# A change to a kernel

A Trainium2 kernel in raw Bass. Each change is traced through the code before it is run; then its result is given, and at the end why.

## The inputs

From the reference program:

~~~python
D_MODEL = 1024
BATCH = 1
SEQ = 256
DEPTH = 2
DEC_BATCH = 8
DEC_SEQ = 8
PAST_LEN = 2048
PAGE_SIZE = 128
N_EVEN = (DEPTH + 1) // 2
N_ODD = DEPTH // 2
RET_HEADS = 4
RET_DK = D_MODEL // 8
RET_DV = D_MODEL // 8
ML_HEADS = 4
ML_DK = D_MODEL // 8
ML_DV = D_MODEL // 8
ML_CONV = 4
HG_HEADS = 8
HG_DK = D_MODEL // 8
HG_DV = D_MODEL // 8
D_FF = 2816
N_EXPERTS = 8
TOP_K = 2
D_FF_EXPERT = 2816
RET_CHUNK = 128
ML_CHUNK = 128
HG_CHUNK = 16
ROPE_BASE = 10000.0
EPS = 1e-6
FORGET_BIAS_LO = 3.0
FORGET_BIAS_HI = 6.0
RET_W = RET_HEADS * RET_DV
ML_W = ML_HEADS * ML_DV
HG_W = HG_HEADS * HG_DV
AB_SPLITS = (RET_HEADS * RET_DK, RET_HEADS * RET_DK, RET_W, RET_W,
             ML_HEADS * ML_DK, ML_HEADS * ML_DK, ML_W, ML_W, ML_HEADS, ML_HEADS)
AB_IN = sum(AB_SPLITS)
C_SPLITS = (HG_HEADS * HG_DK, HG_HEADS * HG_DK, HG_W, HG_W)
C_IN = sum(C_SPLITS)
kernel_name = 'hybrid_retnet_mlstm_hgrn2_moe_step'
~~~

The reference program's inputs, by name, type and shape:

~~~text
x_prompt: float32 [1, 256, 1024]
x_sample: float32 [8, 8, 1024]
state_ret: float32 [1, 8, 4, 128, 128]
state_mlstm_c: float32 [1, 8, 4, 128, 128]
state_mlstm_n: float32 [1, 8, 4, 128]
state_mlstm_m: float32 [1, 8, 4]
state_conv: float32 [1, 8, 3, 1024]
state_hgrn: float32 [1, 8, 8, 128, 128]
ln_mix: float32 [2, 1024]
ln_ffn: float32 [2, 1024]
ln_final: float32 [1024]
w_in_ab: float32 [1, 1024, 4104]
b_gates_ab: float32 [1, 8]
conv_w_ab: float32 [1, 4, 1024]
conv_b_ab: float32 [1, 1024]
ret_gn: float32 [1, 512]
ml_gn: float32 [1, 512]
w_out_ab: float32 [1, 1024, 1024]
w_in_c: float32 [1, 1024, 4096]
hg_lower: float32 [2, 1024]
hg_gn: float32 [1, 1024]
w_out_c: float32 [1, 1024, 1024]
w_ffn_gate: float32 [1, 1024, 2816]
w_ffn_up: float32 [1, 1024, 2816]
w_ffn_down: float32 [1, 2816, 1024]
w_router: float32 [1, 1024, 8]
b_router: float32 [1, 8]
w_moe_gate: float32 [1, 8, 1024, 2816]
w_moe_up: float32 [1, 8, 1024, 2816]
w_moe_down: float32 [1, 8, 2816, 1024]
~~~

## The kernel

This version passes the check below. Parts that the changes do not touch are left out, as marked.

~~~python
import math
from contextlib import ExitStack
import numpy as np
import concourse.bass as bass
from concourse import mybir
F32 = mybir.dt.float32
I32 = mybir.dt.int32
F32R = mybir.dt.float32r
ALU = mybir.AluOpType
ACT = mybir.ActivationFunctionType
AX = mybir.AxisListType
P = 128
D = 1024
KD = D // P
# ... lines 15 to 149 left out
def trunk_kernel(nc, A, O):
    with ExitStack() as ctx:
# ... lines 152 to 154 left out
        def S(name):
            if name not in sems:
                sems[name] = ctx.enter_context(nc.semaphore(name))
            return sems[name]
# ... lines 159 to 194 left out
        Q = region(0, KD, NT)
        K = region(2560, KD, NT)
# ... lines 197 to 214 left out
        LV = [[region(18176 + (2 * s + i) * 4 * NT, 4, NT) for i in range(2)] for s in range(2)]
# ... lines 216 to 367 left out
        def halves(X, j):
            m = 1 << j
            if j >= 3:
                w = X[:, :, 0:TP]
                if j == 7:
                    return w[:, :, 0:P], w[:, :, P:TP], w[:, :, P - 1:P]
                w = w.rearrange("p h (n m) -> p h n m", m=2 * m)
                return w[:, :, :, 0:m], w[:, :, :, m:2 * m], w[:, :, :, m - 1:m]
            w = X.rearrange("p h (n m) -> p (h n) m", m=2 * m)
            return w[:, :, 0:m], w[:, :, m:2 * m], w[:, :, m - 1:m]
        block = ctx.enter_context(nc.Block())
        @block.tensor
        def _(pe):
# ... lines 381 to 553 left out
            def scores(u):
                b = open_bank("dve")
                mm(b[:, 0:TP], K[:, u, 0:P], Q[:, u, 0:TP], start=True, stop=True)
                mm(b[:, TP:TP + P], K[:, u, P:TP], Q[:, u, P:TP], start=True, stop=True)
                ins = mm(b[0:SMP, 384:448], K[:, u, TP:NT], Q[:, u, TP:NT], start=True, stop=True)
                close_bank("dve", ins, ("sc", 0, u))
            def turn_keys(layer, u):
                b = open_bank("act")
                for i, (t0, tn) in enumerate(BLK):
                    ins = nc.tensor.transpose(b[0:tn, i * P:(i + 1) * P], K[:, u, t0:t0 + tn], ident)
# ... lines 564 to 699 left out
                elif name == "center":
                    center(u)
                elif name == "var":
                    head_variances("hn0", u)
                elif name == "mix":
                    head_scale("hn0", u)
                elif name == "conv_out":
                    conv_rows()
                elif name == "n_out":
                    pe.wait_ge(S("n_out"), 1)
                    b = open_bank("act")
                    ins = nc.tensor.transpose(b[0:36, 0:P], NOUT, ident)
                    close_bank("act", ins, "n_out")
            head_variances("hn0", 1)
            def projection_out(kind, src, heads):
                out = {"oab": "mix0_h", "oc": "mix1_h"}[kind]
                w = need_unit(kind, 0, 0)
                b = [open_bank("dve", j) for j in range(2)]
                for k in range(KD):
                    if k == HEADS[1][0]:
                        for u in HEADS[1]:
                            head_scale(heads, u)
                    pe.wait_ge(S(out), k + 1)
                    for j in range(2):
                        ins = product3(b[j][:, 0:NT], [x[:, k, j * P:(j + 1) * P] for x in w], [x[:, k, :] for x in src],
                                       k == 0, k == KD - 1)
                        if k == KD - 1:
                            close_bank("dve", ins, (kind, j))
                used_unit((kind, 0, 0), "dve", (kind, 1))
                for k in range(2, KD):
                    if k % 2 == 0:
                        w = need_unit(kind, k // 4, k % 4 // 2)
                    gemm_tile(w, k % 2 * P, src, "dve", (kind, k), KD)
                    if k % 2:
                        used_unit((kind, k // 4, k % 4 // 2), "dve", (kind, k))
            part.update(act="tail_act", dve="tail_dve")
            projection_out("oab", HA, "hn0")
            HF = (HH_F, HL_F)
            for f in range(FT):
                key = ("ffn", f // 2, f % 2)
                w = need_unit(*key)
                gemm_tile(w, 0, HF, "dve", ("fg", f), KD, "n1_h" if f == 0 else None)
                if f == 0:
                    mean_squares("n1")
                gemm_tile(w, P, HF, "dve", ("fu", f), KD)
                used_unit(key, "dve", ("fu", f))
            for m in range(KD):
                b = open_bank("dve")
                for half in range(2):
                    w = need_unit("fd", m, half)
                    for q in range(FT // 2):
                        k = FT // 2 * half + q
                        if m == 0:
                            pe.wait_ge(S("ff_ready"), k + 1)
                        ins = product3(b[:, 0:NT], [x[:, q, :] for x in w], [x[:, k, :] for x in (FTH, FTL)],
                                       k == 0, k == FT - 1)
                    if half == 0:
                        ins.then_inc(S("fd_half_used"), 1)
                        unit_read[place[("fd", m, 0)]] = (S("fd_half_used"), m + 1)
                close_bank("dve", ins, ("fd", m))
                used_unit(("fd", m, 1), "dve", ("fd", m))
            HC = (HH, HL_C)
            def same_scores(s):
                pe.wait_ge(S("hgrn_k"), 4 * s + 4)
                if s == 0:
                    pe.wait_ge(S("q_silu"), 4)
                else:
                    pe.wait_ge(S("q_silu"), 5)
                for h in range(4 * s, 4 * s + 4, 2):
                    b = open_bank("dve")
                    for j in range(2):
                        for i in range(2):
                            at = slice(i * P, (i + 1) * P)
                            ins = mm(b[:, (2 * j + i) * P:(2 * j + i + 1) * P], K[:, h + j, at], Q[:, h + j, at],
                                     start=True, stop=True)
                    close_bank("dve", ins, ("diag", h))
                b = open_bank("dve")
                for h in range(4):
                    ins = mm(b[0:SMP, h * SMP:(h + 1) * SMP], K[:, 4 * s + h, TP:NT], Q[:, 4 * s + h, TP:NT],
                             start=True, stop=True)
# ... lines 780 to 786 stand in the diff
                        ins = mm(b[:, h * P:(h + 1) * P], L[:, h, 0:P], L[:, h, P:TP], start=True, stop=True)
                    close_bank("dve", ins, ("lv", s, j))
                    return
                for h in range(0, 4, 2):
                    b = open_bank("dve")
                    for q in range(2):
                        for i in range(2):
                            at = slice(i * P, (i + 1) * P)
                            ins = mm(b[:, (2 * q + i) * P:(2 * q + i + 1) * P], L[:, h + q, at], L[:, h + q, at],
                                     start=True, stop=True)
                    close_bank("dve", ins, ("lv", s, j, h) if h == 0 or j < 3 else ("lv", s, j))
                if j < 3:
                    b = open_bank("dve")
                    for h in range(4):
                        ins = mm(b[0:SMP, h * SMP:(h + 1) * SMP], L[:, h, TP:NT], L[:, h, TP:NT], start=True, stop=True)
                    close_bank("dve", ins, ("lv", s, j))
            part.update(tile="tail_dve")
            for n, (name, u) in enumerate(C_STEPS):
                if name in C_GROUP:
                    key = ("c", C_GROUP[name] + u // 4, u % 4 // 2)
                    tile = tile_parts(need_unit(*key), u % 2 * P, HC, "tile", ("c", name, u), KD,
                                      "n2_h" if (name, u) == ("f", 0) else None)
                    def tile_done(key=key, name=("c", name, u)):
                        if name[2] % 2:
                            used_unit(key, "dve", name)
                    if with_next(C_STEPS, n, ("out",)):
                        open_tile.append((tile, tile_done))
                    else:
                        for _ in tile:
                            pass
                        tile_done()
                elif name == "varc":
                    head_variances("hn1", u)
                elif name == "mixc":
                    head_scale("hn1", u)
                elif name == "ms":
                    mean_squares("n2")
                elif name == "rt":
                    token_roots("n2")
                elif name == "v":
                    key = ("c", 4 + u // 6, u // 3 % 2)
                    token_block(need_unit(*key), HC, key, ("V", 1, u // 6), u % 3)
                elif name in ("la", "lb"):
                    if u == 0:
                        same_scores("ab".index(name[1]))
                    else:
                        level_scores("ab".index(name[1]), 8 - u)
                elif name == "turn":
                    pe.wait_ge(S("hgrn_kend"), u // 4 + 1)
                    turn_keys(1, u)
                elif name == "out":
                    after_empty(pe, (("V", 1, u // 4), u % 4 // 2, 2))
                    piece_along(outputs(1, u, PH[:, u, :], lambda: after_empty(pe, ("lv", u // 4, 0)), Q[:, u, TP:NT]))
                elif name == "state":
                    after_empty(pe, (("V", 1, u // 4), u % 4 // 2, 2))
                    state_prompt(1, u)
                    piece_along(state_samples(1, u))
            head_variances("hn1", 1)
            projection_out("oc", (HH, HL_O), "hn1")
            pe.wait_ge(S("router_in"), 32)
            b = open_bank("dve")
            for k in range(KD):
                if k == 4:
                    mean_squares("n3")
                pe.wait_ge(S("n3_value"), k + 1)
                ins = mm(b[0:NE, 0:NT], wrt[:, k, :], U_R[:, k, :], start=(k == 0), stop=(k == KD - 1))
                if k < CREDIT:
                    ins.then_inc(S("unit_used"), 1)
            close_bank("dve", ins, "logit_rows")
            token_roots("n3")
            pe.wait_ge(S("logits_ready"), 1)
            b = open_bank("dve")
            for i, (t0, tn) in enumerate(BLK):
                ins = nc.tensor.transpose(b[0:tn, i * NE:(i + 1) * NE], LGT[:, t0:t0 + tn], ident[0:NE, 0:NE])
            close_bank("dve", ins, "logits")
            for i, (t0, tn) in enumerate(BLK):
                for g in range(2):
                    b = open_bank("act")
                    for k in range(4):
                        ins = nc.tensor.transpose(b[0:tn, k * P:(k + 1) * P], U_R[:, 4 * g + k, t0:t0 + tn], ident)
# ... lines 867 to 903 left out
            def expert_round(it, last):
# ... lines 905 to 921 left out
                def turn(c):
# ... lines 923 to 942 left out
                for p, (kind, c, q) in enumerate(UNITS):
# ... lines 944 to 960 left out
                    if p in after_turn:
                        turn(after_turn[p])
# ... lines 963 to 1068 left out
        def _(act):
# ... lines 1070 to 1140 left out
            def conv_silu(k):
                act.wait_ge(S("conv_sum"), k + 1)
                dst = (Q if k < 4 else K)[:, H4 + k % 4, :]
# ... lines 1144 to 1223 left out
            for name, u in AB_STEPS:
                if name in ("rq", "rk"):
                    split_dense()
                    for h in range(4):
                        if h == 3:
                            split_dense()
                        free(fn((Q, K)[GROUP[name]][:, h, :], take(("ab", GROUP[name], h))[:, 0:NT], ACT.Copy))
# ... lines 1231 to 1303 left out
            def level_exps(s, j):
                act.wait_ge(S(f"level_diff{s}"), 8 - j)
                L = LV[s][j % 2]
                cols = slice(0, TP) if j >= 3 else slice(0, NT)
                fn(L[:, :, cols], L[:, :, cols], ACT.Exp).then_inc(S(f"level_exp{s}"), 1)
            for name, u in C_STEPS:
                if name in ("f", "q") and u < 4:
                    after_empty(act, ("c", name, u))
                    if name == "f":
                        fn(K[:, u, :], K[:, u, :], ACT.Sigmoid).then_inc(S("f_sigmoid"), 1)
                    else:
                        fn(Q[:, u, :], Q[:, u, :], ACT.Silu).then_inc(S("q_silu"), 1)
# ... lines 1316 to 1321 left out
                elif name == "sig":
                    after_empty(act, ("c", "f", 7))
                    fn(K[:, 4:8, :], K[:, 4:8, :], ACT.Sigmoid).then_inc(S("f_sigmoid"), 1)
                elif name == "ln":
                    act.wait_ge(S("hgrn_k"), 4 * u + 4)
                    fn(LV[u][1][:, :, :], LV[u][1][:, :, :], ACT.Ln).then_inc(S("forget_ln"), 1)
                elif name == "silu":
                    after_empty(act, ("c", "q", 7))
                    fn(Q[:, 4:8, :], Q[:, 4:8, :], ACT.Silu).then_inc(S("q_silu"), 1)
# ... lines 1331 to 1336 left out
                elif name == "xend":
                    act.wait_ge(S("end_diff"), u + 1)
                    at = slice(4 * u, 4 * u + 4)
                    fn(LV[u][1][:, :, :], LV[u][1][:, :, :], ACT.Exp).then_inc(S("end_exp"), 1)
                    fn(ES[:, at, :], CUM[:, at, TP:NT], ACT.Exp).then_inc(S("end_exp"), 1)
                elif name == "turn":
# ... lines 1343 to 1444 left out
        def _(dve):
# ... lines 1446 to 1557 left out
            def rope(r):
                X4 = (Q, K)[r][:, 0:H4, :]
# ... lines 1560 to 1589 left out
            def ret_score(u):
                v.tensor_tensor(QE[:, u % 2, :], Q[:, u, TP:NT], qdec[:, u, :], ALU.mult).then_inc(S("qe0"), 1)
# ... lines 1592 to 1596 left out
            def mlstm_score(u):
# ... lines 1598 to 1600 left out
                v.tensor_tensor(QE[:, u % 2, :], Q[:, u, TP:NT], WPS[:, u % 2, :], ALU.mult).then_inc(S("qe0"), 1)
# ... lines 1602 to 1708 left out
                        if tag == "hn1":
                            dve.wait_ge(S("gated1"), u + 1)
                        else:
                            after_empty(dve, ("cen", u))
                        scaled_head(src, tag, u)
                    low(out, u, src, lo)
            def projected_out(kind, tag, row, dst, lo=None, hi=None):
                for k in range(KD):
                    add_to_x((kind, k), k)
                    after_empty(dve, (kind, k))
                    gained(tag, row, k, dst)
                    if k > 0 and lo is not None:
                        low(tag, k - 1, dst, lo, hi)
                    if k > 1:
                        add_squares(tag, k - 1)
                    if k % 2:
                        split_dense()
                if lo is not None:
                    low(tag, KD - 1, dst, lo, hi)
                    add_squares(tag, KD - 1)
                scale_of(tag)
            bound = prm[:, PRM["hg_lower"]:PRM["hg_lower"] + 16].rearrange("p (a b) -> p a b", b=8)
            step(v.tensor_tensor(LBT[:, 2, :], bound[:, 0, :], bound[:, 1, :], ALU.max))
            v.tensor_tensor(LBT[:, 0, :], bound[:, 0, :], LBT[:, 2, :], ALU.subtract)
            v.tensor_tensor(LBT[:, 1, :], bound[:, 1, :], LBT[:, 2, :], ALU.subtract).then_inc(S("lb_max"), 1)
            mix(OR, "hn0", "mix0", HL_A)
            dve.wait_ge(S("lb_exp"), 1)
            step(v.tensor_tensor(LBT[:, 2, :], LBT[:, 0, :], LBT[:, 1, :], ALU.add))
            step(v.reciprocal(LBT[:, 2, :], LBT[:, 2, :]))
            step(v.tensor_tensor(LB, LBT[:, 1, :], LBT[:, 2, :], ALU.mult))
            step(v.tensor_scalar(OMLB, LB, -1.0, 1.0, ALU.mult, ALU.add))
            dve.wait_ge(S("stores"), 16 * 6)
            projected_out("oab", "n1", 0, U_F, HL_F, HH_F)
            for f in range(FT + 1):
                if f < FT:
                    b = take(("fg", f))
                    free(v.tensor_tensor(SG[:, f % NSG, :], b[:, 0:NT], rsq[:, :], ALU.mult))
                if f == FT // 2:
                    v.memset(PH[SMP:P, :, 384:448], 0.0)
                    for i in range(NST):
                        dve.wait_ge(S(f"state_out_{i}"), 16 * len(range(i, KD, NST)))
                if f > 0:
                    dve.wait_ge(S("ff_hi"), f)
                    v.tensor_tensor(FTL[:, f - 1, :], SG[:, (f - 1) % NSG, :], FTH[:, f - 1, :].bitcast(F32),
                                    ALU.subtract).then_inc(S("ff_ready"), 1)
                if f < FT:
                    split_dense()
                    b = take(("fu", f))
                    dve.wait_ge(S("ff_silu"), f + 1)
                    free(v.tensor_tensor(SG[:, f % NSG, :], SG[:, f % NSG, :], b[:, 0:NT], ALU.mult))
            for k in range(KD):
                split_dense()
                b = take(("fd", k))
                free(v.tensor_tensor(SG[:, k % NSG, :], b[:, 0:NT], rsq[:, :], ALU.mult))
                after_empty(dve, ("fd", k))
                v.tensor_tensor(xT[:, k, :], xT[:, k, :], SG[:, k % NSG, :], ALU.add).then_inc(S("fd_added"), 1)
                dve.wait_ge(S("fd_added"), k + 1)
                gained("n2", 8, k, U_C)
                if k > 0:
                    low("n2", k - 1, U_C, HL_C)
                if k > 1:
                    add_squares("n2", k - 1)
                split_dense()
            low("n2", KD - 1, U_C, HL_C)
            add_squares("n2", KD - 1)
            scale_of("n2")
            def forget(h):
                s, i = h // 4, h % 4
                dve.wait_ge(S("f_sigmoid"), h + 1 if s == 0 else 5)
                v.tensor_scalar(LV[s][1][:, i, :], K[:, h, :], OMLB[:, h:h + 1], LB[:, h:h + 1], ALU.mult,
                                ALU.add).then_inc(S("forget"), 1)
                dve.wait_ge(S("forget"), h + 1)
                v.tensor_scalar(K[:, h, :], LV[s][1][:, i, :], -1.0, 1.0, ALU.mult, ALU.add).then_inc(S("hgrn_k"), 1)
            def of_half(X, s, j):
                return halves(X[:, 4 * s:4 * s + 4, :], j)
            def level_differences(s, j):
                ls, lt, _ = halves(LV[s][j % 2], j)
                cs, ct, ref = of_half(CUM, s, j)
                v.tensor_tensor(lt, ct, ref.to_broadcast(list(ct.shape)), ALU.subtract)
                v.tensor_tensor(ls, ref.to_broadcast(list(cs.shape)), cs, ALU.subtract).then_inc(S(f"level_diff{s}"), 1)
# ... lines 1789 to 1796 stand in the diff
                    b = take(("lv", s, j))
                    free(v.tensor_copy(PH[:, 4 * s:4 * s + 4, P:TP], b[:, :].rearrange("p (h n) -> p h n", n=P)))
                    return
                after_empty(dve, ("lv", s, j + 1) if j < 6 else ("diag", s, "s"))
                mask = level[:, j, :].bitcast(mybir.dt.uint32).unsqueeze(1).to_broadcast([P, 2, P])
                for h in range(0, 4, 2):
                    b = take(("lv", s, j, h) if h == 0 or j < 3 else ("lv", s, j))
                    for q in range(2):
                        both = PH[:, 4 * s + h + q, 0:384].rearrange("p (i n) -> p i n", n=P)[:, 0:3:2, :]
                        ins = v.copy_predicated(both, mask, b[:, 2 * q * P:2 * (q + 1) * P].rearrange("p (i n) -> p i n", n=P))
                    free(ins)
                if j < 3:
                    b = take(("lv", s, j))
                    mask = level[0:SMP, j, 0:SMP].bitcast(mybir.dt.uint32).unsqueeze(1).to_broadcast([SMP, 4, SMP])
                    free(v.copy_predicated(PH[0:SMP, 4 * s:4 * s + 4, 384:448], mask,
                                           b[0:SMP, 0:4 * SMP].rearrange("p (h n) -> p h n", n=SMP)))
            def same_scores(s):
                for h in range(4 * s, 4 * s + 4, 2):
                    b = take(("diag", h))
                    for q in range(2):
                        both = PH[:, h + q, 0:384].rearrange("p (i n) -> p i n", n=P)[:, 0:3:2, :]
                        ins = v.tensor_tensor(both, b[:, 2 * q * P:2 * (q + 1) * P].rearrange("p (i n) -> p i n", n=P),
                                              ident.unsqueeze(1).to_broadcast([P, 2, P]), ALU.mult)
                    free(ins)
                b = take(("diag", s, "s"))
                free(v.tensor_tensor(PH[0:SMP, 4 * s:4 * s + 4, 384:448],
                                     b[0:SMP, 0:4 * SMP].rearrange("p (h n) -> p h n", n=SMP),
                                     ident[0:SMP, 0:SMP].unsqueeze(1).to_broadcast([SMP, 4, SMP]), ALU.mult))
            for name, u in C_STEPS:
                if name in C_GROUP:
                    b = take(("c", name, u))
                    if name == "g" and u < 4:
                        after_fill(dve, ("lv", 0, 0))
                    dst = {"f": K, "q": Q, "g": GC}[name]
                    free(v.tensor_tensor(dst[:, u, :], b[:, 0:NT], rsq[:, :], ALU.mult))
                elif name == "wl":
                    split_dense()
                elif name == "v":
                    after_empty(dve, ("n2", "rt"))
                    c, half, i = u // 6, u // 3 % 2, u % 3
                    tn, at = BLK[i][1], 512 * c + 256 * half
                    b = take((("V", 1, c), half, i))
                    free(v.tensor_scalar(V[0:tn, i, at:at + 256], b[0:tn, 0:256], RTOK[0:tn, i:i + 1], None, ALU.mult))
                elif name == "forget":
                    forget(u)
                elif name == "scan":
                    if u == 0:
                        pad_values()
                    dve.wait_ge(S("forget_ln"), u + 1)
                    for h in range(4):
                        ins = v.tensor_tensor_scan(CUM[:, 4 * u + h, :], C("reset"), LV[u][1][:, h, :], 0.0, ALU.mult, ALU.add)
                    step(ins)
                    level_differences(u, 7)
                elif name in ("pa", "pb"):
                    s = "ab".index(name[1])
                    dve.wait_ge(S("q_silu"), 4 + s)
                    level_products(s, 7 - u)
                elif name in ("da", "db"):
                    s = "ab".index(name[1])
                    if u > 1:
                        after_fill(dve, ("lv", s, 9 - u))
                    level_differences(s, 7 - u)
                elif name in ("la", "lb"):
                    s = "ab".index(name[1])
                    if u == 0:
                        same_scores(s)
                    else:
                        level_scores(s, 8 - u)
                elif name == "end":
                    at = slice(4 * u, 4 * u + 4)
                    end = LV[u][1]
                    after_fill(dve, ("lv", u, 1))
                    v.tensor_tensor(end[:, :, 0:TP], CUM[:, at, TP - 1:TP].to_broadcast([P, 4, TP]), CUM[:, at, 0:TP],
                                    ALU.subtract)
                    cs = CUM[:, at, TP:NT].rearrange("p h (b t) -> p h b t", t=TS)
                    v.tensor_tensor(end[:, :, TP:NT].rearrange("p h (b t) -> p h b t", t=TS),
                                    cs[:, :, :, TS - 1:TS].to_broadcast([P, 4, NB, TS]), cs,
                                    ALU.subtract).then_inc(S("end_diff"), 1)
                elif name == "kend":
                    at = slice(4 * u, 4 * u + 4)
                    dve.wait_ge(S("end_exp"), 2 * u + 2)
                    v.tensor_tensor(K[:, at, :], K[:, at, :], LV[u][1][:, :, :], ALU.mult).then_inc(S("hgrn_kend"), 1)
                    v.tensor_tensor(Q[:, at, TP:NT], Q[:, at, TP:NT], ES[:, at, :], ALU.mult).then_inc(S("qe1"), 1)
                elif name == "state":
                    dec = ES[:, u, :].rearrange("p (b t) -> p b t", t=TS)[:, :, TS - 1]
                    new_states(1, u, lambda q: dec[:, q:q + 1])
                elif name == "rootc":
                    head_reciprocals("hn1", u)
                elif name == "mixc":
                    dve.wait_ge(S("gated1"), u + 1)
                    scaled_head(OH, "hn1", u)
                elif name == "gate":
                    dve.wait_ge(S("hn1_squares"), u + 1)
                    dve.wait_ge(S("g_silu"), u // 4 + 1)
                    v.scalar_tensor_tensor(out=OH[:, u, :], in0=OH[:, u, :], scalar=prow("hg_gn", u), in1=GC[:, u, :],
                                           op0=ALU.mult, op1=ALU.mult).then_inc(S("gated1"), 1)
            after_fill(dve, ("lv", 1, 0))
            mix(OH, "hn1", "mix1", HL_O)
            v.memset(HN[SMP:P, 2, :], 0.0)
            v.memset(ONE[SMP:P, 2, :], 0.0)
            projected_out("oc", "n3", 8, U_R)
            b = take("logit_rows")
            dve.wait_ge(S("router_in"), 32)
            free(v.tensor_tensor(LGT, b[0:NE, 0:NT], rsq[0:NE, :], ALU.mult))
            after_empty(dve, "logit_rows")
            v.tensor_scalar(LGT, LGT, brt[:, 0:1], None, ALU.add).then_inc(S("logits_ready"), 1)
            step(v.memset(LG[:, :, :], 0.0))
            b = take("logits")
            v.tensor_copy(LG[:, 0:2, :], b[:, 0:16].rearrange("p (i e) -> p i e", e=NE))
            free(v.tensor_copy(LG[0:SMP, 2, :], b[0:SMP, 16:24]))
            after_empty(dve, "logits")
            c1 = CMP[:, :, :].rearrange("p i (e f) -> p (i e) f", f=NE)
            c2 = CM2[:, :, :].rearrange("p i (e f) -> p (i e) f", f=NE)
            for i in range(3):
                other = LG[:, i, :].unsqueeze(1).to_broadcast([P, NE, NE])
                me = LG[:, i, :].unsqueeze(2).to_broadcast([P, NE, NE])
                v.tensor_tensor(c1[:, i * NE:(i + 1) * NE, :], other, me, ALU.is_gt)
                v.tensor_tensor(c2[:, i * NE:(i + 1) * NE, :], other, me, ALU.is_equal)
            v.reduce_max(V1[:, :], LG[:, :, :], AX.X)
            step(v.memset(RND[:, :], 0.0))
            step(v.tensor_tensor(CM2[:, :, :], CM2[:, :, :], C("tie").unsqueeze(1).to_broadcast([P, 3, 64]), ALU.mult))
            step(v.tensor_tensor(CMP[:, :, :], CMP[:, :, :], CM2[:, :, :], ALU.add))
            step(v.tensor_reduce(SELM[:, :, :].rearrange("p i e -> p (i e)"), c1, AX.X, ALU.add))
            v.tensor_scalar(SELM[:, :, :], SELM[:, :, :], 1.5, None, ALU.is_lt).then_inc(S("chosen"), 1)
            v.tensor_tensor(GATE[:, :, :], LG[:, :, :], V1[:, :].unsqueeze(2).to_broadcast([P, 3, NE]),
                            ALU.subtract).then_inc(S("router_diff"), 1)
            step(v.memset(RANK[:, :, :], 0.0))
            b = take("ranks")
            v.tensor_copy(RANK[:, 0:2, :], b[:, 0:2 * NE].rearrange("p (i e) -> p i e", e=NE))
            v.tensor_copy(RANK[0:SMP, 2, :], b[0:SMP, 2 * NE:3 * NE])
            free(v.reduce_max(RND[:, 0:1], b[:, 24:32], AX.X))
            after_empty(dve, "ranks")
            for i, (t0, tn) in enumerate(BLK):
                v.tensor_scalar(ONE[0:tn, i, :], C("slot", tn), RANK[0:tn, i, 0:1], SELM[0:tn, i, 0:1], ALU.is_equal,
                                ALU.mult).then_inc(S("first_slots"), 1)
            over = float((NE - 1) * CAP)
            v.tensor_scalar(ROW1[:, :, :], RANK[:, :, :], CAP - 0.5, over, ALU.is_gt, ALU.mult)
            v.tensor_scalar(ROW2[:, :, :], RANK[:, :, :], 2 * CAP - 0.5, over, ALU.is_gt, ALU.mult)
            base = C("rowbase").rearrange("p (i e) -> p i e", e=NE)
            dve.wait_ge(S("first_slots"), 3)
            step(v.tensor_tensor(RANK[:, :, :], RANK[:, :, :], base, ALU.add))
            step(v.tensor_tensor(ROW1[:, :, :], ROW1[:, :, :], ROW2[:, :, :], ALU.add))
            step(v.scalar_tensor_tensor(out=RANK[:, :, :], in0=RANK[:, :, :], scalar=1.0, in1=ROW1[:, :, :], op0=ALU.add,
                                        op1=ALU.add))
            dve.wait_ge(S("chosen"), 1)
            step(v.tensor_tensor(RANK[:, :, :], RANK[:, :, :], SELM[:, :, :], ALU.mult))
            v.reduce_max(ROW_OF[:, 0, :], RANK[:, :, :], AX.X)
            step(v.tensor_reduce(ROW_OF[:, 1, :], RANK[:, :, :], AX.X, ALU.add))
            step(v.tensor_tensor(ROW_OF[:, 1, :], ROW_OF[:, 1, :], ROW_OF[:, 0, :], ALU.subtract))
            v.tensor_scalar(IDX[:, :, :], ROW_OF[:, :, :], CAP - 1.0, None, ALU.add).then_inc(S("rows_known"), 1)
            v.tensor_scalar(RND[:, 1:2], RND[:, 0:1], CAP + 0.5, 8.0, ALU.is_gt, ALU.mult).then_inc(S("y_free"), 1)
            step(v.tensor_scalar(RND[:, 2:3], RND[:, 0:1], 2 * CAP + 0.5, 8.0, ALU.is_gt, ALU.mult))
            step(v.tensor_tensor(RND[:, 3:4], RND[:, 1:2], RND[:, 2:3], ALU.add))
            step(v.tensor_scalar(NIT[0:1, 1:2], RND[0:1, 3:4], float(NE - 1), None, ALU.add))
            v.tensor_scalar(NIT[0:1, 0:1], RND[0:1, 3:4], float(NE), None, ALU.add).then_inc(S("rounds_known"), 1)
            def split_low(hi, p):
                s, w = STAGE_OF[p], SLOT_OF[p]
                dve.wait_ge(S("unit_hi"), hi)
                n = unit_size(p)
                v.tensor_tensor(WL[w][:, 0:n], STAGE[:, s, 0:n], WH[w][:, 0:n].bitcast(F32), ALU.subtract).then_inc(
                    S("unit_split"), 1)
            def tokens_low(k, g, first):
                dve.wait_ge(S("xg_high"), k + g + 1)
                hi, lo = [X[:, 4 * g:4 * g + 4, :].rearrange("p k n -> p (k n)") for X in (XGH, XGL)]
# ... lines 1961 to 2038 left out
                step(v.reciprocal(SS[0:tn, i:i + 1], SS[0:tn, i:i + 1]))
                v.scalar_tensor_tensor(out=YN[0:tn, i, :], in0=XA[0:tn, i, :], scalar=SS[0:tn, i:i + 1], in1=GAIN[0:tn],
                                       op0=ALU.mult, op1=ALU.mult).then_inc(S("y_rows"), 1)
            for i, (t0, tn) in enumerate(BLK):
                dve.wait_ge(S("x_rows"), i + 1)
                dve.wait_ge(S("half_sum"), i + 4)
                for g in range(2):
                    at = slice(g * 512, (g + 1) * 512)
                    ins = v.tensor_tensor(XA[0:tn, i, at], XA[0:tn, i, at], banks[(0, 2, 6)[i] + g][0:tn, :], ALU.add)
                ins.then_inc(S("sum_rows"), 1)
                if i == 0:
                    dve.wait_ge(S("gain_in"), 16)
                else:
                    scaled(i - 1, P)
            scaled(2, SMP)
        @block.gpsimd
        def _(pool):
            g = nc.gpsimd
            g.memset(XC[:, :, 0:3], 0.0).then_inc(S("history_zero"), 1)
            g.memset(ZERO[:, :], 0.0).then_inc(S("zero"), 1)
            g.memset(WGH[:, :, :].bitcast(F32), 0.0).then_inc(S("zero"), 1)
            g.memset(WGL[:, :, :].bitcast(F32), 0.0).then_inc(S("zero"), 1)
            def src_of(layer, u):
                if layer:
                    return A["state_hgrn"][0, :, u]
                return A["state_ret"][0, :, u] if u < H4 else A["state_mlstm_c"][0, :, u - H4]
            def dst_of(layer, u):
                if layer:
                    return O["hg_s"][0, :, u]
                return O["ret_s"][0, :, u] if u < H4 else O["mc_s"][0, :, u - H4]
            def load_state(layer, u):
                pool.dma_start(ST[:, u % NST], src_of(layer, u).rearrange("b k v -> k b v")).then_inc(
                    S(f"state_in_{layer}_{u % NST}"), 16)
            def store_state(layer, u):
                after_empty(pool, ("ss", layer, u, 1))
                pool.dma_start(dst_of(layer, u).rearrange("b k v -> k b v"), ST[:, u % NST]).then_inc(
                    S(f"state_out_{u % NST}"), 16)
            def spread(layer, u):
                if u >= 1:
                    after_fill(pool, ("ss", layer, u - 1, 1))
                v1 = V[0:SMP, 2, u * DH:(u + 1) * DH].unsqueeze(1).to_broadcast([SMP, NB // 2, DH])
                m = C("hmask", SMP).unsqueeze(2).to_broadcast([SMP, NB // 2, DH])
                g.tensor_tensor(VX[0:SMP], v1, m, ALU.mult).then_inc(S(f"vx{layer}"), 1)
            pool.dma_start(gbias[:, :], A["b_gates_ab"][0].rearrange("(r h) -> h r", r=2),
                          allow_slow_non_contiguous=True).then_inc(S("rows_in"), 16)
            pool.dma_start(mrow[:, :], A["state_mlstm_m"][0].rearrange("b h -> h b"),
                          allow_slow_non_contiguous=True).then_inc(S("rows_in"), 16)
            pool.dma_start(wrt[:, :, :], A["w_router"][0].rearrange("(k p) e -> p k e", p=P)).then_inc(S("router_in"), 16)
            pool.dma_start(brt[:, :], A["b_router"].rearrange("o e -> e o"),
                          allow_slow_non_contiguous=True).then_inc(S("router_in"), 16)
            pool.wait_ge(S("dense_split"), 5)
            for u in range(NST):
                load_state(0, u)
            stored = [0] * NST
            def conv_tail(k):
                after_empty(pool, ("ab", 4 + k // 4, k % 4))
                g.tensor_copy(CT[:, k, 0:3], XC[:, k % 4, TP:SX])
                tail = XC[:, k % 4, SX:XW].rearrange("p (b t) -> p b t", t=3 + TS)[:, :, TS:TS + 3]
                g.tensor_copy(CT[:, k, 3:27].rearrange("p (b t) -> p b t", t=3), tail).then_inc(S("conv_tail"), 1)
            pool.wait_ge(S("history_zero"), 1)
            for name, u in AB_STEPS:
                if name in ("mq", "mk"):
                    conv_tail(4 * (GROUP[name] - 4) + u)
                elif name == "silu" and u >= 4:
                    pool.wait_ge(S("conv_silu"), u + 1)
                    g.tensor_scalar(K[:, u, :], K[:, u, :], DH ** -0.5, None, ALU.mult).then_inc(S("keys_scaled"), 1)
                elif name == "weigh":
                    if u == 0:
                        pool.wait_ge(S("rope_done"), 2)
                        after_empty(pool, (("V", 0, 0), 2))
                    if u >= H4:
                        after_empty(pool, (("V", 0, 1), (u - H4) // 2, 2))
                    spread(0, u)
                elif name == "state":
                    if 1 <= u <= KD - NST:
                        pool.wait_ge(S(f"state_out_{(u - 1) % NST}"), 16 * stored[(u - 1) % NST])
                        load_state(0, u - 1 + NST)
                    store_state(0, u)
                    stored[u % NST] += 1
            after_fill(pool, ("fd", KD - 1))
# ... lines 2119 to 2126 stand in the diff
                elif name == "state":
                    if 1 <= u <= KD - NST:
                        pool.wait_ge(S(f"state_out_{(u - 1) % NST}"), 16 * stored[(u - 1) % NST])
                        load_state(1, u - 1 + NST)
                    store_state(1, u)
                    stored[u % NST] += 1
            pool.wait_ge(S("rows_written"), 16 * NZERO)
            pool.wait_ge(S("rows_known"), 1)
            for i, (t0, tn) in enumerate(BLK):
                after_empty(pool, ("hn", i, 1))
                for j in range(2):
                    row = bass.IndirectOffsetOnAxis(ap=IDX[0:tn, j, i:i + 1], axis=0)
                    g.indirect_dma_start(XD[:, :], row, HN[0:tn, i, :], None).then_inc(S("rows_sent"), 16)
            def fetch(j, dst, name):
                for i, (t0, tn) in enumerate(BLK):
                    row = bass.IndirectOffsetOnAxis(ap=IDX[0:tn, j, i:i + 1], axis=0)
                    g.indirect_dma_start(dst[0:tn, i, :], None, XD[:, :], row).then_inc(S(f"{name}_in_{i}"), 16)
            pool.wait_ge(S("second_written"), 16)
            fetch(1, Y2, "second")
            pool.wait_ge(S("gain_in"), 16)
            fetch(0, Y1, "first")
            for s in range(NST):
                pool.wait_ge(S(f"state_out_{s}"), 16 * stored[s])
_IN = ["x_prompt", "x_sample", "state_ret", "state_mlstm_c", "state_mlstm_n", "state_mlstm_m", "state_conv",
       "state_hgrn", "ln_mix", "ln_ffn", "ln_final", "w_in_ab", "b_gates_ab", "conv_w_ab", "conv_b_ab", "ret_gn",
       "ml_gn", "w_out_ab", "w_in_c", "hg_lower", "hg_gn", "w_out_c", "w_ffn_gate", "w_ffn_up", "w_ffn_down",
       "w_router", "b_router", "w_moe_gate", "w_moe_up", "w_moe_down"]
_OUT = [("y_prompt", (1, TP, D)), ("y_sample", (NB, TS, D)),
        ("ret_p", (1, 1, 4, DH, DH)), ("ret_s", (1, NB, 4, DH, DH)),
        ("mc_p", (1, 1, 4, DH, DH)), ("mc_s", (1, NB, 4, DH, DH)),
        ("mn_p", (1, 1, 4, DH)), ("mn_s", (1, NB, 4, DH)),
        ("mm_p", (1, 1, 4)), ("mm_s", (1, NB, 4)),
        ("conv_p", (1, 1, 3, D)), ("conv_s", (1, NB, 3, D)),
        ("hg_p", (1, 1, HG, DH, DH)), ("hg_s", (1, NB, HG, DH, DH))]
def kernel(**inputs):
    import concourse.bacc as bacc
    from concourse.bass_utils import run_bass_kernel_spmd
    nc = bacc.Bacc("TRN2", target_bir_lowering=False, num_devices=1)
    arrays = {f"in_{name}": np.ascontiguousarray(inputs[name]) for name in _IN}
    arrays["in_cst"] = constants()
    ins = {name[3:]: nc.dram_tensor(name, a.shape, F32, kind="ExternalInput").ap() for name, a in arrays.items()}
    outs = {name: nc.dram_tensor(f"out_{name}", shape, F32, kind="ExternalOutput").ap() for name, shape in _OUT}
    trunk_kernel(nc, ins, outs)
    r = run_bass_kernel_spmd(nc, [arrays], core_ids=[0])
    return tuple(r.results[0][f"out_{name}"] for name, _ in _OUT)
~~~

## The check

Each version is built for the chip and then run in the instruction-level simulator with its race detector on. The run must end, and the outputs must be finite and agree with the reference within bounds. A version can fail by a data race, a semaphore race, a deadlock, NaN or inf, wrong values, a read of memory that it has not written, or a refusal by the build. The simulator fills memory that was never written with NaN and refuses most reads of bytes that still belong to an earlier tile.

## Change 1, to the kernel above

~~~diff
--- before.py
+++ after.py
@@ -780,7 +780,7 @@
                 close_bank("dve", ins, ("diag", s, "s"))
             def level_scores(s, j):
                 L = LV[s][j % 2]
-                pe.wait_ge(S(f"level_mul{s}"), 8 - j)
+                pe.wait_ge(S(f"level_mul{s}"), (8 - j) * (2 if s == 0 else 1))
                 if j == 7:
                     b = open_bank("dve")
                     for h in range(4):
@@ -1789,8 +1789,10 @@
             def level_products(s, j):
                 ls, lt, _ = halves(LV[s][j % 2], j)
                 dve.wait_ge(S(f"level_exp{s}"), 8 - j)
-                v.tensor_tensor(lt, lt, of_half(Q, s, j)[1], ALU.mult)
-                v.tensor_tensor(ls, ls, of_half(K, s, j)[0], ALU.mult).then_inc(S(f"level_mul{s}"), 1)
+                ins = v.tensor_tensor(lt, lt, of_half(Q, s, j)[1], ALU.mult)
+                if s == 1:
+                    ins = v.tensor_tensor(ls, ls, of_half(K, s, j)[0], ALU.mult)
+                ins.then_inc(S(f"level_mul{s}"), 1)
             level = C("level").rearrange("p (j n) -> p j n", n=P)
             def level_scores(s, j):
                 if j == 7:
@@ -2119,8 +2121,16 @@
             for u in range(NST):
                 pool.wait_ge(S(f"state_out_{u}"), 16 * stored[u])
                 load_state(1, u)
+            def key_product(j):
+                ls = halves(LV[0][j % 2], j)[0]
+                pool.wait_ge(S("level_exp0"), 8 - j)
+                g.tensor_tensor(ls, ls, halves(K[:, 0:4, :], j)[0], ALU.mult).then_inc(S("level_mul0"), 1)
             for name, u in C_STEPS:
-                if name == "turn":
+                if name == "pa":
+                    if u == 0:
+                        pool.wait_ge(S("hgrn_k"), 4)
+                    key_product(7 - u)
+                elif name == "turn":
                     if u % 2 == 0:
                         after_empty(pool, (("V", 1, u // 4), u % 4 // 2, 2))
                     spread(1, u)
~~~

### Trace

1. The diff, hunk by hunk.
 - PE `level_scores`: the wait on `level_mul0` becomes `(8 - j) * 2`. The wait on `level_mul1` stays `8 - j`.
 - DVE `level_products`: for `s == 0` only the `lt` product (LV[0] times Q) stays, with one increment of `level_mul0`. For `s == 1` both products stay, with one increment of `level_mul1`.
 - Pool: a new `key_product(j)` multiplies the `ls` half of `LV[0][j % 2]` by K heads 0..3. It waits on `level_exp0 >= 8 - j` and increments `level_mul0` by 1. It is called at `"pa"` with `7 - u`, and `hgrn_k >= 4` is waited for at u = 0.

2. Totals. There are eight levels, j = 7..0. DVE adds 1 per level and Pool adds 1 per level, so the final count is 16. PE asks for 2 at j = 7, 4 at j = 6, 8 at j = 4 and 16 at j = 0. The totals agree, so a missing increment does not hang PE. For `s == 1` the count is 8 against waits of 1..8, as before.

3. Legality of the Pool operation. `ls` is a view of LV (SBUF) and the other input is K (SBUF). No PSUM operand is involved, which is what the Trainium skill forbids for GpSimd. Shapes:
 - j = 7: both [128, 4, 128].
 - j = 4: both [128, 4, 8, 16], the first half of 32-wide groups over TP = 256.
 - j = 2: [128, 4·NT/8, 4] on both sides.
 `halves(K[:, 0:4, :], j)[0]` matches what `of_half(K, 0, j)[0]` gave. `halves` stands at the outer level, so Pool can call it, and `g` is `nc.gpsimd`. This closes.

4. First reads by Pool. `level_exp0 >= 8 - j` follows ACT's Exp over the whole of `L[:, :, cols]`, which includes the `ls` half. K[0..3] is written by `forget`, which increments `hgrn_k` per head, and Pool waits for 4. The DVE product touches only `lt`, a disjoint half, so the two products of one level do not overlap.

5. Does `level_mul0 >= 2(8 - j)` mean one increment from each engine for every level up to j? Two engines share the counter, so it holds only if neither can run one level ahead while the other is one behind. At j = 7 the total of 2 can be 1 + 1, or DVE 2 + Pool 0, or DVE 0 + Pool 2. The lines that could exclude the last two are needed.

6. DVE running ahead. DVE's second increment is `level_products(0, 6)` at `"pa"`, u = 1. It waits on `level_exp0 >= 2` and on `q_silu`. `level_exp0` reaches 2 through ACT, which waits on `level_diff0 >= 2`, which DVE itself supplies at `"da"`, u = 1. That step has no `after_fill`, since `if u > 1:` guards it. No part of this chain goes through Pool. A DVE wait for PE to fill `("lv", 0, 7)` stands at `"da"`, u = 2, and in `take(("lv", 0, 7))` at `"la"`, u = 1. If `pa 1` comes before both, DVE can bring the count to 2 with Pool still inside its level-7 product. PE would then read `L[:, h, 0:P]`, exactly the half that Pool writes.

7. C_STEPS is left out, so its order must be handled by cases.
 Case X: `pa 1` before `da 2` and before `la 1`. Step 6 applies directly: DVE 2, Pool 0 satisfies PE's wait for 2.
 Case Y: `da u+1` before `pa u`, so that the next difference overlaps the current Exp. Then `da 2` waits for `lv 0 7` before `pa 1`, and DVE cannot run ahead in that manner. Pool must be examined instead.

8. Pool running ahead in case Y. Pool waits only on `level_exp0` and `hgrn_k` within these products. With `da 1` issued before `pa 0`, ACT can finish Exp of levels 7 and 6 without DVE having finished `pa 0`. Pool may then do `key_product(7)` and `key_product(6)`, giving 2 with DVE at 0. PE's wait for 2 passes while DVE still has to write `lt` of level 7, which PE reads as `L[:, h, P:TP]`. Nothing orders Pool's second increment after DVE's first in this case.

9. A middle trip, level 4 (u = 3, PE waits for 8). In case X, DVE can have done levels 7..3 (5 increments) with Pool at 3: total 8. Reaching `pa 4` required `da 4`, which waits for `lv 0 5`, and that leaves Pool's level 4 product free to be late. In case Y, Pool can have 5 and DVE 3, again 8. So wherever one of these orders holds at an interior level, the defect repeats there. At j = 0 the target of 16 is every increment, so only that wait is sound in itself.

10. Is there an order that escapes both? It would need `la u` before `pa u` and `pa u` before `da u+1`. Then `da u+1`'s `after_fill(dve, ("lv", s, 8 - u))`, written in the code as `9 - u` of its own u, would repeat what `take(("lv", s, 8 - u))` had already waited for. The presence of that explicit wait suggests `la` comes after the next `da`, though this is an inference and not a printed order.

11. Would hardware completion order save it? The Trainium skill calls the engines independent, synchronised only through semaphores, and puts GpSimd two-input elementwise work at about half DVE's speed. Pool is the slower writer, so case X could also occur in time, not only in the detector's ordering.

12. Remaining places. `kend` multiplies K[0..3] on DVE after `end_exp`. `"end"` waits for `("lv", 0, 1)` only, so Pool's level-0 read of K is protected only if DVE has taken level 0 first. That order is in C_STEPS and stays open. The reuse of `LV[0][1]` at `da 2` relies on PE's `lv 0 7` fill, which inherits the unsound wait. Pool's new waits depend on ACT and DVE, and no cycle appears in the printed lines.

13. Weighing. Operands, counts and shapes close. The shared counter does not: under both natural orders a PE wait can be met by two increments of one engine in place of one from each. The data race on the LV half is a consequence of that wait, so the semaphore fault is met first. The possible race on K at `kend` ranks below it. The forecast is a semaphore race on `level_mul0`, with some doubt because the step order is not printed.

Verdict before the run: it fails with a semaphore race (chance of passing: 8 in 100).

### Result

The version failed with a semaphore race.

~~~text
SemaphoreRace: PE (I-3656) waits for semaphore $147 level_mul0 >= 2, which can be met by DVE (I-9670) (incremented it to 1), Pool (I-10867) (incremented it to 2) and also by Pool (I-10867) (incremented it to 2), Pool (I-10869) (incremented it to 3): on hardware the wait may pass after either.
~~~

## Trying a fix

Steps 5 and 8 found this. The PE wait for `level_mul0` >= 2 should count DVE I-9670 and Pool I-10867, but Pool I-10867 and I-10869 can meet it alone. Each engine needs its own counter; step 12's K overwrite at `kend` also needs a wait.

~~~diff
--- before.py
+++ after.py
@@ -781,5 +781,7 @@
             def level_scores(s, j):
                 L = LV[s][j % 2]
-                pe.wait_ge(S(f"level_mul{s}"), (8 - j) * (2 if s == 0 else 1))
+                pe.wait_ge(S(f"level_mul{s}"), 8 - j)
+                if s == 0:
+                    pe.wait_ge(S("key_mul0"), 8 - j)
                 if j == 7:
                     b = open_bank("dve")
@@ -1878,4 +1880,6 @@
                     at = slice(4 * u, 4 * u + 4)
                     dve.wait_ge(S("end_exp"), 2 * u + 2)
+                    if u == 0:
+                        dve.wait_ge(S("key_mul0"), 8)
                     v.tensor_tensor(K[:, at, :], K[:, at, :], LV[u][1][:, :, :], ALU.mult).then_inc(S("hgrn_kend"), 1)
                     v.tensor_tensor(Q[:, at, TP:NT], Q[:, at, TP:NT], ES[:, at, :], ALU.mult).then_inc(S("qe1"), 1)
@@ -2125,5 +2129,5 @@
                 ls = halves(LV[0][j % 2], j)[0]
                 pool.wait_ge(S("level_exp0"), 8 - j)
-                g.tensor_tensor(ls, ls, halves(K[:, 0:4, :], j)[0], ALU.mult).then_inc(S("level_mul0"), 1)
+                g.tensor_tensor(ls, ls, halves(K[:, 0:4, :], j)[0], ALU.mult).then_inc(S("key_mul0"), 1)
             for name, u in C_STEPS:
                 if name == "pa":
~~~

Each counter now has one incrementing engine, and PE requires 8 - j from both, reaching 8 and 8 at level 0. PE's fill therefore covers both halves before LV is reused. The wait at `kend` protects K from being overwritten during Pool's last product. It should not close a cycle, because `kend` likely follows every `pa`. The remaining risks are one more semaphore and the left-out step order. Chance of passing: 86 in 100.

The patched version passed the check.

The pass bears out one counter per engine; the patched version was not run on a chip. The patch cures the fault and gives up no part of the change. No run tested the `kend` hunk alone. That `kend` follows every `pa` was a guess at the left-out `C_STEPS`. No other printed place needs mending.

## Why change 1 failed

The rule comes from the message: a wait on a counter is refused when different sets of increments can meet it. Pool's next increment is ordered neither after PE's wait nor after DVE's first increment, so it races. Before the change DVE alone issued both products and incremented once, after the second.

A chip would be exposed too: the Trainium skill (The Big Picture) says that engines synchronise only through semaphores. The failing version was not run on a chip, so wrong data there is not shown.

The trace in hindsight. The forecast of the trace was right. Step 8 decided it: Pool's levels 7 and 6 give 2 with DVE at 0, the alternative in the message. Steps 6 to 10 rested on the unprinted order in `C_STEPS`. The result settles that Pool can run ahead; DVE running ahead, step 6's case, is neither shown nor excluded. The middle-trip counts in step 9, 5 + 3 = 8 either way, are right only as sums: they rest on the unprinted order, and no message shows them. Step 12's "only if DVE has taken level 0 first" is too narrow: the printed `after_fill(dve, ("lv", 0, 0))` at the `"g"` steps would protect K as well, if one stands before `kend`. Its doubt about Pool reading K at level 0 while `kend` rewrites it stays unproved for the failing version; the patched version closes it with `dve.wait_ge(S("key_mul0"), 8)`.

To carry over. When one engine's work is split over two that increment the same semaphore, check whether either can reach its next increment before the other's current one; a doubled target does not mean one increment from each. Also check that later overwrites of the inputs wait for the new reader.
